# A change to a kernel

A Trainium2 kernel in raw Bass. Each change is traced through the code before it is run; then its result is given, and at the end why.

## The inputs

From the reference program:

~~~python
D_MODEL = 1024
BATCH = 1
SEQ = 512
DEPTH = 1
DEC_BATCH = 8
DEC_SEQ = 8
PAST_LEN = 2048
PAGE_SIZE = 128
ROPE_THETA = 500000.0
EPS = 1e-6
H_A = 8
HKV_A = 2
DH_A = 64
ROT_A = DH_A // 4
H_IDX = 4
D_IDX = 64
ROT_IDX = D_IDX // 4
TOPK_MAX = 256
H_B = 8
DN_B = 64
DR_B = 32
DV_B = 64
D_CQ = 384
D_C = 256
PEER_HEADS = 8
N_KEYS = 128
N_EXPERTS = N_KEYS * N_KEYS
D_KEY = 128
PEER_TOPK = 16
Q_BLOCK = 128
PEER_BLOCK = 128
IN_WIDTHS = (H_A * DH_A, HKV_A * DH_A, HKV_A * DH_A, H_IDX * D_IDX, D_IDX, H_IDX, D_CQ, D_C, DR_B)
IN_OFFSETS = tuple(sum(IN_WIDTHS[:i + 1]) for i in range(len(IN_WIDTHS) - 1))
D_IN = sum(IN_WIDTHS)
D_MIX = H_A * DH_A + H_B * DV_B
kernel_name = "hymba_dsa_mla_peer_step"
_drawn_inputs = setup_inputs
def setup_inputs(seed: int = 0) -> dict:
    key = jax.random.key(seed)
    ks = jax.random.split(key, 32)
    f32 = jnp.float32
    n_pages = PAST_LEN // PAGE_SIZE
    n_used = DEC_BATCH * n_pages
    n_phys = n_used + max(1, n_used // 4)
    def nrm(k, shape, scale=1.0):
        return jax.random.normal(k, shape, f32) * scale
    def gain(k, d):
        return 1.0 + 0.05 * jax.random.normal(k, (d,), f32)
    page_table = jax.random.permutation(ks[7], n_phys)[:n_used].reshape(DEC_BATCH, n_pages).astype(jnp.int32)
    return {
        'x_prompt': nrm(ks[0], (BATCH, SEQ, D_MODEL)),
        'x_sample': nrm(ks[1], (DEC_BATCH, DEC_SEQ, D_MODEL)),
        'cache_a_k': nrm(ks[2], (n_phys, PAGE_SIZE, HKV_A, DH_A)),
        'cache_a_v': nrm(ks[3], (n_phys, PAGE_SIZE, HKV_A, DH_A)),
        'cache_a_kidx': nrm(ks[4], (n_phys, PAGE_SIZE, D_IDX)),
        'cache_b_ckv': nrm(ks[5], (n_phys, PAGE_SIZE, D_C)),
        'cache_b_kpe': nrm(ks[6], (n_phys, PAGE_SIZE, DR_B)),
        'page_table': page_table,
        'g_norm_mix': gain(ks[8], D_MODEL),
        'w_in': nrm(ks[9], (D_MODEL, D_IN), D_MODEL ** -0.5),
        'g_q_a': gain(ks[10], DH_A),
        'g_k_a': gain(ks[11], DH_A),
        'g_k_idx': gain(ks[12], D_IDX),
        'g_cq': gain(ks[13], D_CQ),
        'w_uq': nrm(ks[14], (D_CQ, H_B * (DN_B + DR_B)), D_CQ ** -0.5),
        'g_ckv': gain(ks[15], D_C),
        'w_uk': nrm(ks[16], (D_C, H_B * DN_B), D_C ** -0.5),
        'w_uv': nrm(ks[17], (D_C, H_B * DV_B), D_C ** -0.5),
        'g_q_b': gain(ks[18], DN_B + DR_B),
        'g_k_b': gain(ks[19], DN_B + DR_B),
        'w_out': nrm(ks[20], (D_MIX, D_MODEL), D_MIX ** -0.5),
        'g_norm_ffn': gain(ks[21], D_MODEL),
        'w_peer_q': nrm(ks[22], (D_MODEL, PEER_HEADS * D_KEY), D_MODEL ** -0.5),
        'peer_sub_keys': nrm(ks[23], (PEER_HEADS, 2, N_KEYS, D_KEY // 2), (D_KEY // 2) ** -0.5),
        'peer_u': nrm(ks[24], (N_EXPERTS, D_MODEL), D_MODEL ** -0.5),
        'peer_v': nrm(ks[25], (N_EXPERTS, D_MODEL), PEER_HEADS ** -0.5),
    }
def setup_inputs(seed=0):
    import zlib
    import numpy as np
    out = dict(_drawn_inputs(seed))
    spreads = {}
    factors = {'g_q_a': 3.614, 'g_cq': 3.957, 'g_q_b': 4.176, 'g_k_b': 3.906}
    for name, (base, spread) in spreads.items():
        noise = np.random.default_rng([zlib.crc32(name.encode()), seed]).standard_normal(out[name].shape)
        drawn = base * np.exp(spread * noise) if base else spread * noise
        out[name] = __import__('jax').numpy.asarray(drawn.astype(out[name].dtype))
    for name, factor in factors.items():
        out[name] = (out[name] * factor).astype(out[name].dtype)
    return out
~~~

## The kernel

This version passes the check below. Parts that the changes do not touch are left out, as marked.

~~~python
from contextlib import ExitStack
import concourse.bass as bass
from concourse import mybir
F32 = mybir.dt.float32
I32 = mybir.dt.int32
BF16 = mybir.dt.bfloat16
U32 = mybir.dt.uint32
ALU = mybir.AluOpType
ACT = mybir.ActivationFunctionType
AX = mybir.AxisListType.X
ds = bass.ds
P = 128
D = 1024
SEQ = 512
NB, NT = 8, 8
NTOK = NB * NT
# ... lines 17 to 21 left out
HI, DI = 4, 64
HB, DN, DR, DV = 8, 64, 32, 64
DQK = DN + DR
DCQ, DC = 384, 256
# ... lines 26 to 29 left out
KD = D // P
NTILE = SEQ // P + 1
# ... lines 32 to 42 left out
def program(nc, a, o):
    ctx = ExitStack()
    with ctx:
        def sb(name, shape, dt=F32):
            return ctx.enter_context(nc.sbuf_tensor(name, shape, dt))
        def sem(name):
            return ctx.enter_context(nc.semaphore(name))
        ident = sb("ident", [P, P])
# ... lines 51 to 53 left out
        rope_a = tables[:, SEQ + 384:SEQ + 384 + 16 * NTILE].rearrange("p (s t k) -> p s t k", s=2, t=NTILE)
        rope_b = tables[:, SEQ + 384 + 16 * NTILE:].rearrange("p (s t k) -> p s t k", s=2, t=NTILE)
        g_cols = sb("g_cols", [P, KD + DCQ // P])
# ... lines 57 to 61 left out
        stat = sb("stat", [P, 64])
        xall = sb("xall", [P, NTILE, D])
# ... lines 64 to 96 left out
        w_uq = work.view(DCQ // P, HB * DQK)
        cur = work.view(DIN)
        xn = work.view(D)
        xT = work.view(2, KD, P)
        cqT = work.view(DCQ // P, P)
# ... lines 102 to 104 left out
        cur_sq = [work.view(HA + KVA, DH), work.view(DI), vb[:, NTILE - 1, 0:DCQ], work.view(DC)]
        up_sq = cur[:, 0:2 * HB * DQK]
        ki2 = work.view(2 * DI)
# ... lines 108 to 112 left out
        HBUF_AT = SIZE - 2 * D
        ATT_END = KEPT_END + 11108
        att = Region(KEPT_END, ATT_END)
        s_cur = att.view(2, SEQ)
        P_CUR_AT = att.at
        p_cur = att.view(2, SEQ)
        pT = att.view(2, SEQ)
        o_blk = att.view(2, KD, P)
        assert KTOP_P == P and KTOP_S == 8 * 32
        sel = att.view(3, SEQ)
# ... lines 123 to 125 left out
        early = Region(OT_AT, OT_AT + 4 * D)
        relus = [None, Region(P_CUR_AT, P_CUR_AT + 2 * SEQ).view(HI, 2 * P), early.view(HI, 3 * P), early.view(HI, 4 * P)]
        hbuf = Region(HBUF_AT, HBUF_AT + D).view(D)
        ukT = Region(HBUF_AT, HBUF_AT + D).view(4, DC)
        sk = Region(HBUF_AT + D, SIZE).view(PH * 2, DK // 2)
        after = Region(ATT_END, HBUF_AT)
        g_ffn = after.view(D)
# ... lines 133 to 143 left out
        w_out = after.view(KD, D)
        X_END = 7816
        EXTRA = 6
        ring = [Region(X_END + r * D, KEPT_END).view(D) for r in range(EXTRA)]
        ring.append(tables[:, 0:D])
        ring.append(Region(HBUF_AT + D, SIZE).view(D))
        ring += [Region(W_OUT_PLACE + c * D, W_OUT_PLACE + KD * D).view(D) for c in range(KD)]
# ... lines 151 to 172 left out
        mixer = Region(X_END + EXTRA * D, KEPT_END)
# ... lines 174 to 211 left out
        w_q0 = [X.view(D), X.view(D), ring[0], ring[1], ring[2], ring[EXTRA + 1]]
# ... lines 213 to 221 left out
        h_now = ctx.enter_context(nc.psum_tensor("h_now", [P, D], F32))
        ps = [ctx.enter_context(nc.psum_tensor(f"ps{i}", [P, 512], F32)) if i not in (1, 4) else h_now[:, 512 * (i // 4):512 * (i // 4) + 512] for i in range(8)]
        ident_in = sem("ident_in")
        g_mix_in = sem("g_mix_in")
        const_in = sem("const_in")
        w_in_in = [sem(f"w_in_in{i}") for i in range(4)]
        x0_in = sem("x0_in")
        x_in = sem("x_in")
        weights_in = sem("weights_in")
        x_sum = sem("x_sum")
# ... lines 232 to 238 stand in the diff
        cur_mean = sem("cur_mean")
        cur_root = sem("cur_root")
        cur_normed = sem("cur_normed")
        cur_turned = sem("cur_turned")
        latents_ready = sem("latents_ready")
        up_done = sem("up_done")
        up_ready = sem("up_ready")
        up_mean = sem("up_mean")
        up_root = sem("up_root")
        up_normed = sem("up_normed")
        up_turned = sem("up_turned")
        tile_kept = sem("tile_kept")
        rows_out = sem("rows_out")
        rows_left = sem("rows_left")
        S = {n: sem(n) for n in (
# ... lines 254 to 263 left out
        landed = [sem(f"landed{r}") for r in range(NRING)]
# ... lines 265 to 287 left out
        SHARES = [(38, 54, 3, 4), (100, 160, 2, 3), (167, 184, 1, 2), (258, 275, 1, 2), (362, 480, 3, 5), (480, 496, 1, 2), (SEQ, STEPS, 1, 2)]
        def on_dve(m):
            k = m + LAG
            for k0, k1, part, whole in SHARES:
                if k0 <= k < k1:
                    return m < SEQ and m * part % whole < part
# ... lines 294 to 372 left out
        def unit(n):
# ... lines 374 to 378 left out
            g, c = i // 2, i % 2
            r = slice(64 * c, 64 * c + 64)
# ... lines 381 to 393 stand in the diff
            sp.dma_start(ones[:], a["c_ones"]).then_inc(const_in, 16)
            sp.dma_start(new_keys[:], a["c_new_keys"]).then_inc(const_in, 16)
# ... lines 396 to 398 left out
            def row(name, n):
                return a[name].rearrange("(o d) -> o d", o=1).broadcast_to([P, n])
            sp.dma_start(g_kidx[:], row("g_k_idx", DI)).then_inc(const_in, 16)
            sp.dma_start(g_ckv[:], row("g_ckv", DC)).then_inc(const_in, 16)
            sp.dma_start(g_qk[:, 0, :], row("g_q_b", DQK)).then_inc(const_in, 16)
# ... lines 404 to 409 stand in the diff
                    out = o[f"{dst}_{name}"]
                    rows = out[t * P:(t + 1) * P, :] if dst == "p" else out
# ... lines 412 to 417 stand in the diff
                sp.sem_inc(rows_left, 1)
            sp.wait_ge(cur_normed, NTILE)
# ... lines 420 to 422 left out
            def load_w_out(dst, c0, w, s):
                for k in range(KVA):
                    rows = a["w_out"][k * G * DH:(k + 1) * G * DH, c0:c0 + w].rearrange("(g d) n -> d g n", g=G)
                    sp.dma_start(dst[k * DH:(k + 1) * DH, 0:G, :], rows).then_inc(s, 16)
                sp.dma_start(dst[:, G:, :], a["w_out"][HA * DH:, c0:c0 + w].rearrange("(c p) n -> p c n", p=P)).then_inc(s, 16)
            def load_w_q0(c, s):
                sp.dma_start(w_q0[c % 6][:], a["w_peer_q"][c * P:(c + 1) * P, :]).then_inc(s, 16)
            sp.wait_ge(proj_done, 4 * NTILE)
            sp.dma_start(g_ffn[:], row("g_norm_ffn", D)).then_inc(S["g_ffn_in"], 16)
# ... lines 432 to 434 left out
            load_w_out(w_out, 0, D, S["w_out_in"])
# ... lines 436 to 477 left out
            def y_store(t):
# ... lines 479 to 481 left out
                dst = o["p_y"][t * P:(t + 1) * P, :] if t < NTILE - 1 else o["s_y"]
                sp.dma_start(dst, xall[0:P if t < NTILE - 1 else NTOK, t, :]).then_inc(S["y_out"], 16)
# ... lines 484 to 497 left out
        def _(pool):
            for c in range(KD):
                pool.dma_start(w_in[:, c, :], a["w_in"][c * P:(c + 1) * P, :]).then_inc(w_in_in[c // 2], 16)
# ... lines 501 to 567 left out
        def _(act):
            sc = nc.scalar.activation
            def x_square(t):
                sc(xn[:], xall[:, t, :], ACT.Square, accum_out=stat[:, 0:1]).then_inc(x_sum, 1)
# ... lines 572 to 590 stand in the diff
                for i in range(2):
                    sc(qbT[:, 4 * i:4 * i + 4, cols], ps[i][0:DQK, :].rearrange("p (g k) -> p g k", g=4), ACT.Copy)
                    last = sc(kbT[:, 4 * i:4 * i + 4, cols], ps[6 + i][0:DQK, :].rearrange("p (g k) -> p g k", g=4), ACT.Copy)
# ... lines 594 to 598 left out
                act.wait_ge(up_mean, t + 1)
                sc(stat[:, 32:48], stat[:, 32:48], ACT.Sqrt).then_inc(up_root, 1)
# ... lines 601 to 612 stand in the diff
                sc(ckvT[:], ps[6][:, 0:2 * P].rearrange("p (c k) -> p c k", c=2), ACT.Copy)
                sc(qaT[:, :, cols], ps[0][:].rearrange("p (g k) -> p g k", g=G), ACT.Copy)
# ... lines 615 to 620 left out
                qb2 = qb[:].rearrange("p h d -> p (h d)")
                sc(qb2[:, 0:512], ps[0][:], ACT.Copy)
# ... lines 623 to 630 stand in the diff
            def keep_latents_s():
                act.wait_ge(cur_turned, NTILE)
                for c in range(3):
                    sc(cqT[:, c, :], ps[6][:, c * P:c * P + P], ACT.Copy, scale=g_cols[:, KD + c:KD + c + 1])
# ... lines 635 to 637 left out
            def keep_up_s():
# ... lines 639 to 642 left out
                sc(qiT[:, :, S_COLS], ps[6][:, 256:512].rearrange("p (g k) -> p g k", g=2), ACT.Copy).then_inc(up_ready, 1)
# ... lines 644 to 646 left out
                    last = sc(qbT[:, 4 * i:4 * i + 4, S_COLS], ps[6 + i][0:DQK, :].rearrange("p (g k) -> p g k", g=4), ACT.Copy)
                last.then_inc(tile_kept, 1)
# ... lines 649 to 662 stand in the diff
            def keep_index(i):
                for h in range(HI):
# ... lines 665 to 706 left out
            def norm(t, junk):
                hold(act, S["mixed"], 2 * t + 2)
                sc(junk, xall[:, t, :], ACT.Square, accum_out=stat[:, 40:41]).then_inc(x_sum, 1)
# ... lines 710 to 734 left out
            for n in range(NU):
                blk, kind, nk, q, keys, values, chunk, col, scale = unit(n)
                act.wait_ge(S["biased"], n + 1)
                hold(act, S["p_turned"], n - 1)
                sc(p_cur[:, n % 2, 0:nk], s_cur[:, n % 2, 0:nk], ACT.Exp, scale=scale, bias=stat[:, 2 + n % 2:3 + n % 2],
# ... lines 740 to 804 left out
            def mixer_b(b):
# ... lines 806 to 830 left out
                sc(s_s[:], s_s[:], ACT.Exp, scale=DQK ** -0.5).then_inc(S["b_exped"], 1)
# ... lines 832 to 849 left out
            def index_rows():
                for q in range(5):
                    yield
                    act.wait_ge(S["i_rows"], q + 1)
                    src = ps[3 + 2 * (q % 2)][0:NTOK, :]
                    if q < 4:
                        in_order = i_row[0:NTOK, 0:PAST].rearrange("t (p j) -> t j p", j=PART)
                        sc(in_order[:, 4 * q:4 * q + 4, :], src.rearrange("t (j p) -> t j p", j=4), ACT.Copy).then_inc(S["i_kept"], 1)
                    else:
                        sc(i_row[0:NTOK, PAST:PAST + NT], src[:, 0:NT], ACT.Copy).then_inc(S["i_kept"], 1)
# ... lines 860 to 879 left out
            def mixer_a(b):
# ... lines 881 to 897 left out
                sc(sa_s[:], sa_s[:], ACT.Exp, scale=DH ** -0.5).then_inc(S["a_exped"], 1)
# ... lines 899 to 906 left out
            def latent():
# ... lines 908 to 913 left out
                act.drain()
# ... lines 915 to 927 left out
            for k in range(STEPS):
# ... lines 929 to 934 left out
                if 0 <= m < NCOLS:
# ... lines 936 to 939 left out
                    if not on_dve(m):
                        act.wait_ge(landed[r], landing["v", t, n])
                        sc(ring[r][:], ring[r][:], ACT.Copy, scale=wts[:, t % 2, n:n + 1]).then_inc(S["v_scaled"], 1)
# ... lines 943 to 947 left out
        def _(dve):
            v = nc.vector
            def settle():
                dve.drain()
            def rope(x, n, half, tab, t):
                shape = [P, n, half]
                cos = tab[:, 0, t:t + 1, :].broadcast_to(shape)
                sin = tab[:, 1, t:t + 1, :].broadcast_to(shape)
                x1, x2 = x[:, :, 0:half], x[:, :, half:2 * half]
                tmp = [rt[:, i, 0:n * half].rearrange("p (n k) -> p n k", n=n) for i in range(4)]
# ... lines 958 to 964 left out
                settle()
            def x_norm(t):
# ... lines 967 to 975 stand in the diff
                for sq, (c0, w) in zip(cur_sq, at_cols):
                    x = cur[:, c0:c0 + w]
# ... lines 978 to 986 left out
                v.tensor_scalar(stat[:, 27:28], stat[:, 27:28], 1.0 / DCQ, EPS, ALU.mult, ALU.add)
                v.tensor_scalar(stat[:, 28:29], stat[:, 28:29], 1.0 / DC, EPS, ALU.mult, ALU.add).then_inc(cur_mean, 1)
                dve.wait_ge(cur_root, t + 1)
                v.reciprocal(stat[:, 16:29], stat[:, 16:29])
                settle()
                heads = cur[:, 0:640].rearrange("p (h d) -> p h d", d=DH)
                v.tensor_tensor(heads, heads, stat[:, 16:26].unsqueeze(2).broadcast_to([P, 10, DH]), ALU.mult)
                v.tensor_scalar(cur[:, OCQ:OCQ + DCQ], cur[:, OCQ:OCQ + DCQ], stat[:, 27:28], None, ALU.mult)
# ... lines 995 to 998 left out
                v.tensor_tensor(heads[:, 0:HA], heads[:, 0:HA], g_heads[:, 0:1, :].broadcast_to([P, HA, DH]), ALU.mult)
                v.tensor_tensor(heads[:, HA:], heads[:, HA:], g_heads[:, 1:2, :].broadcast_to([P, KVA, DH]), ALU.mult)
# ... lines 1001 to 1003 left out
                rope(cur[:, OKPE:OKPE + DR].unsqueeze(1), 1, 16, rope_b, t)
                last = v.tensor_copy(ki2[:].rearrange("p (a d) -> p a d", a=2), cur[:, OKI:OKI + DI].unsqueeze(1).broadcast_to([P, 2, DI]))
                if t < NTILE - 1:
                    dve.wait_ge(tile_kept, t + 1)
                    last = v.tensor_copy(kb[:, :, DN:DQK], cur[:, OKPE:OKPE + DR].unsqueeze(1).broadcast_to([P, HB, DR]))
                last.then_inc(cur_normed, 1)
            def norm_up(t):
                dve.wait_ge(up_ready, t + 1)
# ... lines 1012 to 1022 left out
                v.reciprocal(stat[:, 32:32 + n], stat[:, 32:32 + n])
                settle()
                for i, x in reversed(list(enumerate(both))):
# ... lines 1026 to 1040 stand in the diff
            seen = [causal[:, 384 - i * P:384 - i * P + (i + 1) * P] for i in range(4)]
            def sum_index(i):
                dve.wait_ge(S["idx_relu"], HI * i)
# ... lines 1044 to 1048 left out
            def diagonals():
                for h in range(HI):
                    last = v.tensor_scalar(w_diag[0:NTOK, h, :], ident[0:NTOK, 0:NTOK], wi[0:NTOK, 4, h:h + 1], (HI * DI) ** -0.5, ALU.mult, ALU.mult)
                last.then_inc(S["w_diag"], 1)
            sum_index(1)
            def mix_add(t, banks):
                for j, bank in enumerate(banks):
                    dve.wait_ge(S["o_up"], 2 * t + 2 if t < 2 else 4 + KD)
                    x1 = xall[:, t, 512 * j:512 * j + 512]
                    v.tensor_tensor(x1, x1, ps[bank][:], ALU.add).then_inc(S["mixed"], 1)
            def norm(t):
                yield
                dve.wait_ge(x_sum, NTILE + t + 1)
                v.tensor_scalar(stat[:, 41:42], stat[:, 40:41], 1.0 / D, EPS, ALU.mult, ALU.add).then_inc(x_mean, 1)
# ... lines 1063 to 1065 left out
                v.reciprocal(stat[:, 43:44], stat[:, 42:43])
                settle()
                v.scalar_tensor_tensor(hbuf[:], xall[:, t, :], stat[:, 43:44], g_ffn[:], ALU.mult, ALU.mult).then_inc(S["h_row"], 1)
# ... lines 1069 to 1072 left out
            def out(n):
                blk, kind, nk, q, keys, values, chunk, col, scale = unit(n)
# ... lines 1075 to 1078 left out
            def invert(n):
                dve.wait_ge(S["exped"], n + 1)
                v.reciprocal(stat[:, 6 + n % 2:7 + n % 2], stat[:, 4 + n % 2:5 + n % 2])
# ... lines 1082 to 1085 left out
            def choose_experts(t, h0=0, h1=PH):
# ... lines 1087 to 1091 left out
                def top16(values, indices, scores, n):
                    half = n // 2
                    for x in range(n):
                        v.max(values(x)[:, 0:8], scores(x))
                        if x == half - 1:
# ... lines 1097 to 1099 left out
                    for x in range(n):
                        v.max_index(indices(x)[:, 0:8], values(x)[:, 0:8], scores(x))
                        if x == half - 1:
# ... lines 1103 to 1105 left out
                    for x in range(n):
                        v.match_replace(scores(x), values(x)[:, 0:8], scores(x), TAKEN)
                        if x == half - 1:
# ... lines 1109 to 1111 left out
                    for x in range(n):
                        v.max(values(x)[:, 8:16], scores(x))
                        if x == half - 1:
# ... lines 1115 to 1117 left out
                    for x in range(n):
                        v.max_index(indices(x)[:, 8:16], values(x)[:, 8:16], scores(x))
                        if x == half - 1:
# ... lines 1121 to 1125 left out
                for i0, i1, w, at in ((0, 4, TK, 0), (4, TK, 4, 4 * TK)):
                    n = i1 - i0
                    v.tensor_tensor(cand[:, h0:h1, at:at + n * w].rearrange("p h (i j) -> p h i j", i=n), sv[:, h0:h1, 0, i0:i1].unsqueeze(3).broadcast_to([P, heads, n, w]),
                                    sv[:, h0:h1, 1, 0:w].unsqueeze(2).broadcast_to([P, heads, n, w]), ALU.add)
# ... lines 1130 to 1152 left out
                for half in range(2):
                    place = cib[:, half, h0:h1].rearrange("p h k -> p (h k)").unsqueeze(2).broadcast_to([P, heads * TK, TK])
                    v.tensor_tensor(hot[:, h0 * TK:h1 * TK], place, iota16_b.unsqueeze(1).broadcast_to([P, heads * TK, TK]), ALU.is_equal)
# ... lines 1156 to 1158 left out
                    v.tensor_tensor(hot4, hot4, sif[:, h0:h1, half, :].unsqueeze(2).broadcast_to([P, heads, TK, TK]), ALU.mult)
                    settle()
                    yield
                    v.tensor_reduce(esel[:, half, h0:h1], hot4, AX, ALU.add)
# ... lines 1163 to 1166 left out
                v.tensor_tensor(cv[:, h0:h1], cv[:, h0:h1], m_gate[:, h0:h1].unsqueeze(2).broadcast_to([P, heads, TK]), ALU.subtract).then_inc(S["f_centered"], 1)
                yield
                v.scalar_tensor_tensor(experts[:, t, h0 * TK:h1 * TK].unsqueeze(1), esel[:, 0:1, h0:h1].rearrange("p a h k -> p a (h k)"), float(NK),
# ... lines 1170 to 1177 left out
                v.reciprocal(m_gate[:, h0:h1], m_gate[:, h0:h1])
                settle()
                v.tensor_tensor(gates[:, t, h0 * TK:h1 * TK].rearrange("p (h k) -> p h k", h=heads), cv[:, h0:h1], m_gate[:, h0:h1].unsqueeze(2).broadcast_to([P, heads, TK]), ALU.mult)
# ... lines 1181 to 1183 left out
            for n in range(NU):
                blk, kind, nk, q, keys, values, chunk, col, scale = unit(n)
# ... lines 1186 to 1190 left out
                v.tensor_scalar(stat[:, 2 + n % 2:3 + n % 2], stat[:, n % 2:n % 2 + 1], -scale, None, ALU.mult).then_inc(S["biased"], 1)
# ... lines 1192 to 1235 left out
            def mixer_b(b):
# ... lines 1237 to 1273 left out
                v.tensor_scalar(m_diag[0:NTOK, :], ident[0:NTOK, 0:NTOK], stat[0:NTOK, 20:21], None, ALU.mult).then_inc(S["bm_diag"], 1)
# ... lines 1275 to 1277 left out
                v.tensor_tensor(s_s[:], s_s[:], ps[2][:, P:P + NTOK].unsqueeze(1).broadcast_to([P, NPG + 1, NTOK]), ALU.subtract).then_inc(S["b_centered"], 1)
# ... lines 1279 to 1291 left out
            def index():
# ... lines 1293 to 1295 left out
                for b in range(NB):
# ... lines 1297 to 1301 left out
                    v.scalar_tensor_tensor(w_relu[:, NPG:, :], ps[5][:, 0:HI * NT].unsqueeze(1), 0.0, w, ALU.max, ALU.mult).then_inc(S["i_evac"], 1)
# ... lines 1303 to 1421 left out
            def mixer_a(b):
                for j in range(12):
                    for i, (g0, g1) in enumerate(((0, 8), (8, 16), (16, 17))):
                        if j == (5, 9, 11)[i]:
                            n = g1 - g0
                            dve.wait_ge(S["a_scored"], 3 * b + i + 1)
                            m = sel_s[:, g0:g1, b * NT:(b + 1) * NT].unsqueeze(2).broadcast_to([P, n, HA, NT])
# ... lines 1429 to 1438 left out
                v.tensor_scalar(a_diag[0:NTOK, :], ident[0:NTOK, 0:NTOK], stat[0:NTOK, 22:23], None, ALU.mult).then_inc(S["am_diag"], 1)
# ... lines 1440 to 1442 left out
                v.tensor_tensor(sa_s[:], sa_s[:], ps[5][:, 0:NTOK].unsqueeze(1).broadcast_to([P, NPG + 1, NTOK]), ALU.subtract).then_inc(S["a_centered"], 1)
# ... lines 1444 to 1450 left out
                v.reciprocal(stat[0:NTOK, 23:24], ps[3][0:NTOK, P:P + 1])
# ... lines 1452 to 1456 left out
            def mix_sample():
# ... lines 1458 to 1460 left out
                for j, bank in enumerate((3, 5)):
                    x1 = xall[:, NTILE - 1, 512 * j:512 * j + 512]
                    v.tensor_tensor(x1, x1, ps[bank][:], ALU.add).then_inc(S["mixed"], 1)
                yield
            def y_add(t):
# ... lines 1466 to 1468 left out
                for j, bank in enumerate((3, 5)):
                    n = P if t < NTILE - 1 else NTOK
                    x1 = xall[0:n, t, 512 * j:512 * j + 512]
# ... lines 1472 to 1482 left out
            for k in range(STEPS):
# ... lines 1484 to 1499 left out
                if 0 <= m < NCOLS and on_dve(m):
# ... lines 1501 to 1504 left out
                    v.scalar_tensor_tensor(xall[:, t, :], ring[r][:], wts[:, t % 2, n:n + 1], xall[:, t, :], ALU.mult, ALU.add).then_inc(S["v_mixed"], 1)
# ... lines 1506 to 1514 left out
            v.tensor_tensor(accT[:, :, 0:NTOK], accT[:, :, 0:NTOK], accT[:, :, NTOK:2 * NTOK], ALU.add).then_inc(S["accT_s"], 1)
            all_of(y_add(NTILE - 1))
# ... lines 1517 to 1530 stand in the diff
                for c in range(k0, k1):
                    last = te.matmul(ps[2 + i][:, 0:w], xT[:, t % 2, c, :], w_in[:, c, c0:c0 + w], start=(c == 0), stop=(c == KD - 1))
                if k1 == KD:
                    last.then_inc(proj_done, 1)
            def turn_cur(t):
                pe.wait_ge(cur_normed, t + 1)
                pe.wait_ge(tile_kept, t + 1)
                for g in range(G):
                    te.transpose(ps[0][:, g * P:(g + 1) * P], cur[:, g * P:(g + 1) * P], ident[:])
                te.transpose(ps[1][:, 0:P], cur[:, OKA:OKA + P], ident[:])
                for c in range(3):
                    te.transpose(ps[1][:, (c + 1) * P:(c + 2) * P], cur[:, OCQ + c * P:OCQ + (c + 1) * P], ident[:])
                for c in range(2):
                    te.transpose(ps[6][:, c * P:(c + 1) * P], cur[:, OCKV + c * P:OCKV + (c + 1) * P], ident[:])
                te.transpose(ps[6][:, 2 * P:3 * P], ki2[:], ident[:])
                for c in range(2):
                    last = te.transpose(ps[7][:, c * P:(c + 1) * P], cur[:, OQI + c * P:OQI + (c + 1) * P], ident[:])
                last.then_inc(cur_turned, 1)
            def up(t):
# ... lines 1550 to 1555 left out
                    te.matmul(ps[6][:], ckvT[:, c, :], w_uk[:, c, :], start=(c == 0), stop=(c == 1))
                for c in range(2):
                    last = te.matmul(ps[7][:], ckvT[:, c, :], w_uv[:, c, :], start=(c == 0), stop=(c == 1))
# ... lines 1559 to 1566 stand in the diff
                    last = te.transpose(ps[6 + h // 4][0:DQK, (h % 4) * P:(h % 4 + 1) * P], kb[:, h, :], ident[:])
                last.then_inc(up_turned, 1)
            def project(t):
                pe.wait_ge(xT_ready, t + 2)
                project_group(t + 1, 0)
                if t:
                    turn_qk(t - 1)
                project_group(t + 1, 1)
                turn_cur(t)
# ... lines 1576 to 1584 stand in the diff
                pe.wait_ge(tile_kept, NTILE)
                for c in range(3):
                    te.transpose(ps[6][:, c * P:(c + 1) * P], cur[:, OCQ + c * P:OCQ + (c + 1) * P], ident[:])
                te.transpose(ps[6][:, 3 * P:], ki2[:], ident[:])
                for g in range(G):
                    last = te.transpose(ps[7][:, g * P:(g + 1) * P], cur[:, g * P:(g + 1) * P], ident[:])
                last.then_inc(cur_turned, 1)
            def up_s():
# ... lines 1593 to 1597 left out
                for c in range(2):
                    last = te.transpose(ps[6][:, 256 + c * P:256 + (c + 1) * P], cur[:, OQI + c * P:OQI + (c + 1) * P], ident[:])
                last.then_inc(up_done, 1)
            def turn_q_s():
                pe.wait_ge(up_normed, NTILE)
# ... lines 1603 to 1609 stand in the diff
                for i, (c0, w) in enumerate(group_cols(DIN)):
# ... lines 1611 to 1619 stand in the diff
                for h in range(HI):
                    if i == 1:
                        pe.wait_ge(cur_ready, 4 * (NTILE - 1) + h + 1)
# ... lines 1623 to 1630 left out
            def prepare():
# ... lines 1632 to 1638 left out
                for i in range(2):
                    hold(pe, S["qabs_ready"], i)
                    for h in range(4):
                        for c in range(2):
                            last = te.transpose(ps[6 + h // 2][0:DN, (h % 2) * DC + c * P:(h % 2) * DC + (c + 1) * P], w_uk[:, c, (4 * i + h) * DN:(4 * i + h + 1) * DN], ident[:])
# ... lines 1644 to 1656 left out
                for h in range(PH):
                    last = te.transpose(ps[6 + h // 4][:, (h % 4) * P:(h % 4 + 1) * P], sk[:, 2 * h:2 * h + 2, :].rearrange("p a d -> p (a d)"), ident[:])
                last.then_inc(S["sk_turned"], 1)
            def score(n):
                blk, kind, nk, q, keys, values, chunk, col, scale = unit(n)
                te.matmul(ps[n % 2][:, 0:nk], q, keys, start=True, stop=True).then_inc(S["scored"], 1)
            def attend(n):
                blk, kind, nk, q, keys, values, chunk, col, scale = unit(n)
# ... lines 1665 to 1669 left out
            def turn_o(blk):
# ... lines 1671 to 1678 left out
                for c in range(KD):
                    last = te.transpose(ps[6 + c // 4][:, (c % 4) * P:(c % 4 + 1) * P], o_blk[:, blk % 2, c, :], ident[:])
# ... lines 1681 to 1697 left out
            def score_keys(j, bank):
                for x in range(4):
                    h, half = 4 * (j // 2) + x, j % 2
                    r = slice(64 * half, 64 * half + 64)
                    last = te.matmul(ps[bank][:, x * P:(x + 1) * P], qpT[r, h, :], skT[r, h, :], start=True, stop=True)
                last.then_inc(S["routed"], 1)
            def first_route():
                pe.wait_ge(S["h_row"], 1)
                pe.wait_ge(S["oT_ready"], 3)
                for c in range(KD):
                    last = te.transpose(ps[6 + c // 4][:, (c % 4) * P:(c % 4 + 1) * P], hbuf[:, c * P:(c + 1) * P], ident[:])
# ... lines 1709 to 1735 left out
            for n in range(NU):
# ... lines 1737 to 1739 left out
                for k in range(blk + 1):
                    last = te.transpose(ps[2 + n % 2][:, k * P:(k + 1) * P], p_cur[:, n % 2, k * P:(k + 1) * P], ident[:])
# ... lines 1742 to 1762 left out
            def route(t, packed=False):
# ... lines 1764 to 1766 left out
                for c in range(KD):
                    last = te.transpose(ps[3 + 2 * (c // 4)][:, (c % 4) * P:(c % 4 + 1) * P], hbuf[:, c * P:(c + 1) * P], ident[:])
# ... lines 1769 to 1793 left out
            def mixer_b(b):
                n0 = (NPG + 1) * b
                cols = slice(b * NT, (b + 1) * NT)
                for q in range(NPG + 4):
# ... lines 1798 to 1801 left out
                    if 0 <= g <= NPG:
                        dst = ps[0][:, 3 * P:3 * P + NTOK].rearrange("p (h t) -> p h t", h=HB)
# ... lines 1804 to 1829 left out
                te.transpose(ps[2][0:NTOK, 0:P], m_s[:], ident[:]).then_inc(S["bm_turned"], 1)
# ... lines 1831 to 1852 left out
            def index():
                for b in range(NB):
# ... lines 1855 to 1865 left out
                    for g in range(NPG + 1):
                        dst = (ps[3][:, g * 32:g * 32 + 32] if g < NPG else ps[5][:, 0:32]).rearrange("p (h t) -> p h t", h=HI)
# ... lines 1868 to 1872 left out
            def index_rows():
                pe.wait_ge(S["i_summed"], NB)
                for q, (g0, n) in enumerate(group_cols(NPG + 1, 4)):
                    hold(pe, S["i_kept"], q - 1)
                    for g in range(n):
                        last = te.transpose(ps[3 + 2 * (q % 2)][0:NTOK, g * P:(g + 1) * P], i_all[:, g0 + g, :], ident[:])
# ... lines 1879 to 1881 left out
            def chosen_keys():
# ... lines 1883 to 1886 left out
                for q in range(2):
                    for g in range(8):
                        last = te.transpose(ps[3 + 2 * q][:, g * NTOK:(g + 1) * NTOK], i_row[0:NTOK, (8 * q + g) * P:(8 * q + g + 1) * P], ident[0:NTOK, 0:NTOK])
# ... lines 1890 to 1892 left out
                te.transpose(ps[3][0:NT, 0:NTOK], news_of(), ident[0:NTOK, 0:NTOK]).then_inc(S["i_back"], 1)
# ... lines 1894 to 1897 left out
            def mixer_a(b):
# ... lines 1899 to 1901 left out
                for q in range(6):
# ... lines 1903 to 1914 left out
                    if q < 5:
# ... lines 1916 to 1920 left out
                        for g in range(n):
                            last = te.transpose(ps[3][:, g * P:(g + 1) * P], k_s[:, g0 + g, :], ident[:])
# ... lines 1923 to 1927 left out
                te.transpose(ps[3][0:NTOK, 0:P], a_m[:], ident[:]).then_inc(S["am_turned"], 1)
# ... lines 1929 to 1946 left out
                te.transpose(ps[5][:, 0:NTOK], oa_s[0:NTOK, :], ident[0:NTOK, 0:NTOK]).then_inc(S["ao_turned"], 1)
# ... lines 1948 to 1969 left out
            def y_turn(t):
# ... lines 1971 to 1982 left out
                for c in range(KD):
                    last = te.transpose(ps[3 + 2 * (c // 4)][0:n, (c % 4) * P:(c % 4 + 1) * P], accT[:, c, 0:n], ident[:])
# ... lines 1985 to 1993 left out
            for k in range(STEPS):
                m = k - LAG - 1
                if 0 <= m < NCOLS and not on_dve(m):
# ... lines 1997 to 2005 left out
                    for c in range(KD):
                        last = te.matmul(ps[6 + c // 4][:, (c % 4) * P:(c % 4 + 1) * P], ring[r][:, c * P:(c + 1) * P], ident[:], is_transpose=True,
# ... lines 2008 to 2012 left out
_INS = ["x_prompt", "x_sample", "cache_a_k", "cache_a_v", "cache_a_kidx", "cache_b_ckv", "cache_b_kpe", "page_table",
        "g_norm_mix", "w_in", "g_q_a", "g_k_a", "g_k_idx", "g_cq", "w_uq", "g_ckv", "w_uk", "w_uv", "g_q_b", "g_k_b",
        "w_out", "g_norm_ffn", "w_peer_q", "peer_sub_keys", "peer_u", "peer_v"]
_OUTS = [("p_y", (SEQ, D)), ("s_y", (NTOK, D)),
         ("p_a_k", (SEQ, 128)), ("p_a_v", (SEQ, 128)), ("p_a_kidx", (SEQ, DI)), ("p_b_ckv", (SEQ, DC)), ("p_b_kpe", (SEQ, DR)),
         ("s_a_k", (NTOK, 128)), ("s_a_v", (NTOK, 128)), ("s_a_kidx", (NTOK, DI)), ("s_b_ckv", (NTOK, DC)), ("s_b_kpe", (NTOK, DR))]
_SHAPES = [(1, SEQ, D), (NB, NT, D), (1, SEQ, KVA, DH), (1, SEQ, KVA, DH), (1, SEQ, DI), (1, SEQ, DC), (1, SEQ, DR),
           (NB, NT, KVA, DH), (NB, NT, KVA, DH), (NB, NT, DI), (NB, NT, DC), (NB, NT, DR)]
def shape_constants():
# ... lines 2022 to 2024 left out
    pos[:NTILE - 1] = np.arange(SEQ, dtype=f).reshape(NTILE - 1, P)
    pos[NTILE - 1, :NTOK] = np.tile(PAST + np.arange(NT, dtype=f), NB)
    def rope(n_rot):
        half = n_rot // 2
        inv = (f(THETA) ** (-np.arange(half, dtype=f) * f(2.0) / f(n_rot))).astype(f)
        ang = (pos[:, :, None] * inv[None, None, :]).astype(f)
        tab = np.stack([np.cos(ang), np.sin(ang)]).astype(f)
        return np.ascontiguousarray(tab.transpose(2, 0, 1, 3))
    j = np.arange(SEQ + 384)[None, :] - 384
# ... lines 2034 to 2037 left out
    return {"c_ones": np.ones((P, P), f), "c_new_keys": new_keys, "c_new_rows": new_rows, "c_eighth": (np.arange(P) % (PAGE // 16)).astype(f).reshape(P, 1), "c_iota16": np.tile(np.arange(TK, dtype=f), (P, 1)),
            "c_ident": np.eye(P, dtype=f), "c_rope_a": rope(16), "c_rope_b": rope(32), "c_causal": causal}
def kernel(**inputs):
    import numpy as _np
# ... lines 2042 to 2044 left out
    nc = _bacc.Bacc("TRN2", target_bir_lowering=False, num_devices=1)
    arrays, aps = {}, {}
# ... lines 2047 to 2052 stand in the diff
    outs = {n: nc.dram_tensor("out_" + n, s, _mybir.dt.float32, kind="ExternalOutput").ap() for n, s in _OUTS}
    program(nc, aps, outs)
    r = _run(nc, [{"in_" + n: x for n, x in arrays.items()}], core_ids=[0]).results[0]
    return tuple(r["out_" + n].reshape(s) for (n, _), s in zip(_OUTS, _SHAPES))
~~~

## The check

Each version is built for the chip and then run in the instruction-level simulator with its race detector on. The run must end, and the outputs must be finite and agree with the reference within bounds. A version can fail by a data race, a semaphore race, a deadlock, NaN or inf, wrong values, a read of memory that it has not written, or a refusal by the build. The simulator fills memory that was never written with NaN and refuses most reads of bytes that still belong to an earlier tile.

## Change 1, to the kernel above

~~~diff
--- before.py
+++ after.py
@@ -232,7 +232,7 @@
         x_mean = sem("x_mean")
         x_root = sem("x_root")
         x_normed = sem("x_normed")
-        x_turned = sem("x_turned")
+        xT_in = sem("xT_in")
         xT_ready = sem("xT_ready")
         proj_done = sem("proj_done")
         cur_ready = sem("cur_ready")
@@ -381,13 +381,13 @@
             return blk, kind, nk, qaT[r, g, rows], kaT[r, 0:nk], [va[:, k, c * DH:(c + 1) * DH] for k in range(blk + 1)], g, 64 * c, DH ** -0.5
         @block.sync
         def _(sp):
+            def load_xT(t):
+                sp.dma_start(xT[:, t % 2, :, :].rearrange("p c k -> p (c k)"), a["x_turned"][t * P:(t + 1) * P, :]).then_inc(xT_in, 16)
+            load_xT(0)
+            sp.dma_start(g_cols[:, 0:KD], a["g_norm_mix"]).then_inc(g_mix_in, 16)
+            sp.dma_start(g_cols[:, KD:], a["g_cq"]).then_inc(g_mix_in, 16)
             sp.dma_start(xall[:, 0, :], a["x_prompt"][0, 0:P, :]).then_inc(x0_in, 16)
             sp.dma_start(ident[:], a["c_ident"]).then_inc(ident_in, 16)
-            sp.dma_start(ki2[0:KD, :], a["g_norm_mix"].rearrange("(c p) -> c p", p=P)).then_inc(g_mix_in, 16)
-            sp.dma_start(ki2[KD:KD + DCQ // P, :], a["g_cq"].rearrange("(c p) -> c p", p=P)).then_inc(g_mix_in, 16)
-            sp.dma_start(xall[:, 1:4, :], a["x_prompt"][:, P:, :].rearrange("a (t p) d -> p (a t) d", p=P)).then_inc(x_in, 16)
-            for half in range(2):
-                sp.dma_start(xall[NTOK * half:NTOK * (half + 1), 4, :], a["x_sample"].rearrange("a t d -> (a t) d")).then_inc(x_in, 16)
             sp.dma_start(rope_a[:], a["c_rope_a"]).then_inc(const_in, 16)
             sp.dma_start(rope_b[:], a["c_rope_b"]).then_inc(const_in, 16)
             sp.dma_start(causal[:], a["c_causal"]).then_inc(const_in, 16)
@@ -404,6 +404,12 @@
             sp.dma_start(g_qk[:, 1, :], row("g_k_b", DQK)).then_inc(const_in, 16)
             sp.dma_start(g_heads[:, 0, :], row("g_q_a", DH)).then_inc(const_in, 16)
             sp.dma_start(g_heads[:, 1, :], row("g_k_a", DH)).then_inc(const_in, 16)
+            sp.wait_ge(w_in_in[2], 32)
+            load_xT(1)
+            sp.wait_ge(w_in_in[3], 32)
+            sp.dma_start(xall[:, 1:4, :], a["x_prompt"][:, P:, :].rearrange("a (t p) d -> p (a t) d", p=P)).then_inc(x_in, 16)
+            for half in range(2):
+                sp.dma_start(xall[NTOK * half:NTOK * (half + 1), 4, :], a["x_sample"].rearrange("a t d -> (a t) d")).then_inc(x_in, 16)
             def store(t, dst):
                 n = P if dst == "p" else NTOK
                 for name, c0, w in (("a_k", OKA, 128), ("a_v", OVA, 128), ("a_kidx", OKI, DI), ("b_ckv", OCKV, DC), ("b_kpe", OKPE, DR)):
@@ -412,6 +418,9 @@
                     sp.dma_start(rows, cur[0:n, c0:c0 + w]).then_inc(rows_out, 16)
             sp.sem_inc(rows_left, 1)
             for t in range(NTILE - 1):
+                if t + 2 < NTILE:
+                    sp.wait_ge(proj_done, 4 * (t + 1))
+                    load_xT(t + 2)
                 sp.wait_ge(cur_normed, t + 1)
                 store(t, "p")
                 sp.wait_ge(rows_out, 16 * 5 * (t + 1))
@@ -572,19 +581,15 @@
             def x_scale(t):
                 act.wait_ge(x_mean, t + 1)
                 sc(stat[:, 2:3], stat[:, 1:2], ACT.Sqrt).then_inc(x_root, 1)
-            def keep_x(t):
-                act.wait_ge(x_turned, t + 1)
-                for c in range(KD):
-                    last = sc(xT[:, t % 2, c, :], ps[c // 4][:, (c % 4) * P:(c % 4 + 1) * P], ACT.Copy, scale=g_cols[:, c:c + 1])
-                last.then_inc(xT_ready, 1)
             def keep_projected(t):
+                act.wait_ge(x_normed, t + 1)
                 for i, (c0, w) in enumerate(group_cols(DIN)):
                     act.wait_ge(proj_done, 4 * t + i + 1)
                     src, dst = ps[2 + i][:, 0:w], cur[:, c0:c0 + w]
                     if i == 0:
                         src = src.rearrange("p (k g d) -> p k g d", k=KVA, g=G)
                         dst = dst.rearrange("p (g k d) -> p k g d", k=KVA, g=G)
-                    sc(dst, src, ACT.Copy).then_inc(cur_ready, 1)
+                    sc(dst, src, ACT.Copy, scale=stat[:, 56 + t:57 + t]).then_inc(cur_ready, 1)
             def keep_qk(t):
                 cols = slice(t * P, (t + 1) * P)
                 act.wait_ge(up_turned, t + 1)
@@ -601,12 +606,12 @@
             def project(t):
                 cols = slice(t * P, (t + 1) * P)
                 root_cur(t)
-                if t + 2 < NTILE:
-                    x_square(t + 2)
+                if t == 0:
+                    act.wait_ge(x_in, 48)
+                x_square(t + 1)
                 if t:
                     keep_qk(t - 1)
-                if t + 2 < NTILE:
-                    x_scale(t + 2)
+                x_scale(t + 1)
                 act.wait_ge(cur_turned, t + 1)
                 for c in range(3):
                     sc(cqT[:, c, :], ps[1][:, P + c * P:2 * P + c * P], ACT.Copy, scale=g_cols[:, KD + c:KD + c + 1])
@@ -623,8 +628,6 @@
                 sc(qb2[:, 512:768], ps[1][:, 0:256], ACT.Copy)
                 sc(kb[:, :, 0:DN], ps[6][:].rearrange("p (h d) -> p h d", h=HB), ACT.Copy)
                 sc(vb[:, t, :], ps[7][:], ACT.Copy).then_inc(up_ready, 1)
-                if t + 2 < NTILE:
-                    keep_x(t + 2)
                 root_up(t)
                 keep_projected(t + 1)
             S_COLS = slice(SAMP, SAMP + P)
@@ -649,14 +652,7 @@
             act.wait_ge(x0_in, 16)
             x_square(0)
             x_scale(0)
-            act.wait_ge(g_mix_in, 33)
-            sc(g_cols[:], ps[7][:, 0:KD + DCQ // P], ACT.Copy)
-            act.drain()
-            keep_x(0)
-            act.wait_ge(x_in, 48)
-            x_square(1)
-            x_scale(1)
-            keep_x(1)
+            act.wait_ge(g_mix_in, 32)
             keep_projected(0)
             for t in range(NTILE - 1):
                 project(t)
@@ -967,9 +963,10 @@
                 dve.wait_ge(x_sum, t + 1)
                 v.tensor_scalar(stat[:, 1:2], stat[:, 0:1], 1.0 / D, EPS, ALU.mult, ALU.add).then_inc(x_mean, 1)
                 dve.wait_ge(x_root, t + 1)
-                v.reciprocal(stat[:, 3:4], stat[:, 2:3])
-                settle()
-                v.tensor_scalar(xn[:], xall[:, t, :], stat[:, 3:4], None, ALU.mult).then_inc(x_normed, 1)
+                v.reciprocal(stat[:, 56 + t:57 + t], stat[:, 2:3]).then_inc(x_normed, 1)
+            def scale_x(t):
+                dve.wait_ge(xT_in, 16 * (t + 1))
+                v.tensor_tensor(xT[:, t % 2, :, :], xT[:, t % 2, :, :], g_cols[:, 0:KD].unsqueeze(2).broadcast_to([P, KD, P]), ALU.mult).then_inc(xT_ready, 1)
             def norm_cur(t):
                 dve.wait_ge(cur_ready, 4 * (t + 1))
                 at_cols = ((0, 640), (OKI, DI), (OCQ, DCQ), (OCKV, DC))
@@ -1026,15 +1023,17 @@
                     v.tensor_tensor(x[:], x[:], stat[:, 32 + HB * i:40 + HB * i].unsqueeze(2).broadcast_to([P, HB, DQK]), ALU.mult)
                 settle()
                 v.tensor_tensor(qb[:], qb[:], g_qk[:, 0:1, :].broadcast_to([P, HB, DQK]), ALU.mult).then_inc(up_normed, 1)
+            dve.wait_ge(g_mix_in, 32)
+            scale_x(0)
             x_norm(0)
-            dve.wait_ge(x_turned, 1)
-            x_norm(1)
+            scale_x(1)
             dve.wait_ge(const_in, NCONST)
             v.tensor_tensor(g_qk[:, 0, :], g_qk[:, 0, :], g_qk[:, 1, :], ALU.mult).then_inc(tile_kept, 1)
             for t in range(NTILE - 1):
                 norm_cur(t)
+                x_norm(t + 1)
                 if t + 2 < NTILE:
-                    x_norm(t + 2)
+                    scale_x(t + 2)
                 norm_up(t)
             norm_cur(NTILE - 1)
             rows = [sel[:, i - 1, 0:(i + 1) * P] for i in range(1, 4)]
@@ -1517,14 +1516,6 @@
         @block.tensor
         def _(pe):
             te = nc.tensor
-            pe.wait_ge(ident_in, 16)
-            pe.wait_ge(g_mix_in, 32)
-            te.transpose(ps[7][:, 0:KD + DCQ // P], ki2[0:KD + DCQ // P, :], ident[0:KD + DCQ // P, 0:KD + DCQ // P]).then_inc(g_mix_in, 1)
-            def turn_x(t):
-                pe.wait_ge(x_normed, t + 1)
-                for c in range(KD):
-                    last = te.transpose(ps[c // 4][:, (c % 4) * P:(c % 4 + 1) * P], xn[:, c * P:(c + 1) * P], ident[:])
-                last.then_inc(x_turned, 1)
             def project_group(t, i, k0=0, k1=KD):
                 c0, w = group_cols(DIN)[i]
                 pe.wait_ge(cur_ready, 4 * (t - 1) + i + 1)
@@ -1559,8 +1550,6 @@
                 last.then_inc(up_done, 1)
             def turn_qk(t):
                 pe.wait_ge(up_normed, t + 1)
-                if t + 2 < NTILE:
-                    pe.wait_ge(xT_ready, t + 3)
                 for h in range(HB):
                     te.transpose(ps[h // 4][0:DQK, (h % 4) * P:(h % 4 + 1) * P], qb[:, h, :], ident[:])
                 for h in range(HB):
@@ -1576,9 +1565,6 @@
                 project_group(t + 1, 2, 0, KD // 2)
                 up(t)
                 project_group(t + 1, 2, KD // 2, KD)
-                if t + 2 < NTILE:
-                    pe.wait_ge(up_ready, t + 1)
-                    turn_x(t + 2)
                 project_group(t + 1, 3)
             def turn_cur_s():
                 pe.wait_ge(cur_normed, NTILE)
@@ -1603,7 +1589,6 @@
                 for h in range(HB):
                     last = te.transpose(ps[6 + h // 4][0:DQK, (h % 4) * P:(h % 4 + 1) * P], qb[:, h, :], ident[:])
                 last.then_inc(up_turned, 1)
-            turn_x(0)
             pe.wait_ge(xT_ready, 1)
             for c in range(KD):
                 pe.wait_ge(w_in_in[c // 2], 32)
@@ -1611,9 +1596,8 @@
                     last = te.matmul(ps[2 + i][:, 0:w], xT[:, 0, c, :], w_in[:, c, c0:c0 + w], start=(c == 0), stop=(c == KD - 1))
                     if c == KD - 1:
                         last.then_inc(proj_done, 1)
-                if c == KD - 3:
-                    turn_x(1)
             pe.wait_ge(weights_in, 48)
+            pe.wait_ge(ident_in, 16)
             for t in range(NTILE - 1):
                 project(t)
             def score_index(i):
@@ -2047,6 +2031,10 @@
     for name in _INS:
         arrays[name] = _np.ascontiguousarray(inputs[name])
     arrays["page_table"] = _np.ascontiguousarray(_np.repeat(arrays["page_table"].T, P // NPG, axis=0))
+    x = _np.concatenate([arrays["x_prompt"].reshape(SEQ, D), arrays["x_sample"].reshape(NTOK, D), arrays["x_sample"].reshape(NTOK, D)])
+    arrays["x_turned"] = _np.ascontiguousarray(x.reshape(NTILE, P, KD, P).transpose(0, 3, 2, 1)).reshape(NTILE * P, D)
+    for name in ("g_norm_mix", "g_cq"):
+        arrays[name] = _np.ascontiguousarray(arrays[name].reshape(-1, P).T)
     arrays.update(shape_constants())
     for name, x in arrays.items():
         aps[name] = nc.dram_tensor("in_" + name, x.shape, _mybir.dt.from_np(x.dtype), kind="ExternalInput").ap()
~~~

### Trace

1. The hunks, in order.
 - Semaphores: `x_turned` goes and `xT_in` comes, one semaphore for all loads.
 - SP head: `load_xT(0)` fills `xT[:, 0]`. The gains go straight into `g_cols`. The `x_in` loads leave this place.
 - SP after constants: wait for `w_in_in[2]`, `load_xT(1)`, wait for `w_in_in[3]`, then the three `x_in` loads.
 - SP store loop: `load_xT(t + 2)` after `proj_done >= 4 * (t + 1)`.
 - ACT: `keep_x` is removed. `keep_projected` waits for `x_normed` and scales by `stat[:, 56 + t]`. `project` squares tile t+1. The prologue is shortened.
 - DVE: `x_norm` ends at the reciprocal. `scale_x` multiplies `xT` in place by `g_cols`. The call order changes.
 - PE: the gain transpose, `turn_x`, the `xT_ready` wait in `turn_qk` and the `up_ready` wait are removed. The `ident_in` wait moves.
 - Host: a new array `x_turned`, and turned gains.

2. Host layout. `x` has 512 + 64 + 64 = 640 rows. `x.reshape(5,128,8,128).transpose(0,3,2,1)` has axes t, feature within chunk, chunk, token. Rows `t*P:(t+1)*P` therefore give partition = feature, free = (c, k), which matches `xT[:, t % 2, c, k]`. The gain `reshape(-1, P).T` gives `[128, 8]` and `[128, 3]`, matching `g_cols[:, 0:KD]` and `g_cols[:, KD:]`. `aps` is built over `arrays.items()` after both, so `a["x_turned"]` exists. Shapes close.

3. Arithmetic. Is moving the row norm past the matmul legal? The projection is linear, and the output partition of `ps[2 + i]` is the token, so the per-partition scale `stat[:, 56 + t:57 + t]` is 1/rms of that token. The feature gain sits on partition p, chunk c of `xT`, which is what `g_cols[:, 0:KD].unsqueeze(2)` gives. Columns 56 to 60 lie inside the 64-wide `stat`. The printed uses of other columns do not reach them; omitted lines may use more.

4. `stat` handshakes. ACT writes column 0 in `x_square(t)`. DVE waits `x_sum >= t+1`, reads it and writes column 1 with `x_mean`. ACT reads column 1 only after that and writes column 2 with `x_root`. DVE reads column 2 and raises `x_normed`. `x_square(t+1)` comes after ACT's `x_mean >= t+1` wait, so column 0 has been read. `x_scale(t+1)` rewrites column 2 only after `x_mean >= t+2`, which DVE raises after the reciprocal; `keep_projected(t)` has also waited for `x_normed`. The dropped `settle()` has no later DVE reader of that column in the printed code. Closed.

5. Deadlock for t = 0. DVE does `scale_x(0)`, `x_norm(0)`, `scale_x(1)`, constants, `norm_cur(0)`. ACT does square and scale 0, then `keep_projected(0)` after `x_normed >= 1` and `proj_done`. PE needs `xT_ready >= 1` and the `w_in` loads. Then `root_cur(0)` meets `norm_cur(0)`, and ACT waits `x_in >= 48`, whose loads wait only on `w_in_in[3]`. The Pool queue issues those loads with no printed wait. `x_norm(1)` needs `x_square(1)`, which precedes `x_scale(1)`. `scale_x(2)` needs `xT_in >= 48`; `load_xT(2)` needs `proj_done >= 4`, reached already. No cycle.

6. Middle and last trips. At t = 2, SP loads tile 4 after `proj_done >= 12`, into slot 0, last read by tile 2. DVE scales it after `norm_cur(2)` and `x_norm(3)`. PE `project(3)` waits `xT_ready >= 5`. At t = 3 neither SP nor DVE loads or scales; ACT still makes `x_square(4)`, and DVE `x_norm(4)`. `x_sum` ends at 5, as `norm` expects with `NTILE + t + 1`. Slot reuse is ordered by completed matmuls. Closed.

7. PSUM after the removals. `turn_x` was the user of banks 0 and 1 that needed `xT_ready` in `turn_qk`. Now `turn_qk(t)` waits `up_normed >= t+1`, and `norm_up` waits `up_ready >= t+1`, which ACT raises after emptying banks 0, 1, 6 and 7. `turn_cur` waits `tile_kept >= t+1`, raised after `keep_qk`. The first transpose using `ident` is now in `project(0)`, after `pe.wait_ge(ident_in, 16)`. Closed.

8. `xT_in` counts. Writer increments: each `load_xT` gives 16, all on one semaphore. Waits: `dve.wait_ge(xT_in, 16 * (t + 1))`, so 16 for tile 0, 32 for tile 1. Can a later load be in flight while an earlier one is not finished? Between `load_xT(0)` and `load_xT(1)` SP has only `sp.wait_ge(w_in_in[2], 32)` printed. That counts two Pool-issued `w_in` loads, which say nothing of `load_xT(0)`. SP itself never waits on `xT_in`, and those loads do not depend on DVE. Lines 396 to 398 are left out, but they sit among constant loads and are unchanged, so they cannot name the new semaphore.

9. Does issue order on one queue rescue it? The Trainium skill's DMA page says completion is not FIFO per issuing engine, and that with two DMAs in flight on one semaphore the wait for the earlier can pass on the later one's engine increments. The simple bound: load 0 at 15 and load 1 at 1 gives 16, but DVE first waits for `g_mix_in` at 32, whose two DMAs SP issued behind load 0. Each engine's increment lands after its earlier writes, so that wait excludes this for `scale_x(0)`.

10. The same test on the next pair. `load_xT(2)` is issued after `proj_done >= 4`. That proves tile 0 was projected, hence `xT_in >= 16` was seen, but not that load 1 has landed: the tile 0 matmuls need only `xT_ready >= 1`. DVE's wait for 32 can be met by increments of loads 1 and 2. From `load_xT(3)` on, SP has first waited on `rows_out` for stores issued behind the load before, so that load is covered.

11. Contrast with the other counts: `const_in` is waited at `NCONST`, `x_in` at its full 48, `g_mix_in` at its full 32, and each `w_in_in[i]` at its full 32. Those waits cover every increment of the semaphore, so no ambiguity arises. `rows_out` is waited by SP before the next store. `xT_in` alone has partial thresholds with a later load not ordered behind the wait.

12. Weighing. Layout, norm, PSUM and slot reuse close. The open fault is the threshold of 32 on `xT_in` while the next load may already increment it. The consequent early read of `xT` is a data race too, but it follows from the ambiguous wait, so the semaphore is met first. The pacing by `w_in` makes a real mishap unlikely in time, so a checker that orders DMAs of one queue might let it through. The forecast is a semaphore race at `scale_x`'s wait.

Verdict before the run: it fails with a semaphore race (chance of passing: 24 in 100).

### Result

The version failed with a semaphore race.

~~~text
SemaphoreRace: DVE (I-8297) waits for semaphore $114 xT_in >= 32, which can be met by SP (I-72) (incremented it to 32) and also by SP (I-79) (incremented it to 48): on hardware the wait may pass after either.
~~~

## Trying a fix

Step 10 names this fault: DVE's wait for 32 on `xT_in` is `scale_x(1)`; I-72 and I-79 are `load_xT(1)` and `load_xT(2)`. A repair must issue each load only after the previous one's full count. Waiting inside `load_xT` also orders step 8's first pair and all later ones.

~~~diff
--- before.py
+++ after.py
@@ -383,4 +383,6 @@
         def _(sp):
             def load_xT(t):
+                if t:
+                    sp.wait_ge(xT_in, 16 * t)
                 sp.dma_start(xT[:, t % 2, :, :].rearrange("p c k -> p (c k)"), a["x_turned"][t * P:(t + 1) * P, :]).then_inc(xT_in, 16)
             load_xT(0)
~~~

With the wait in `load_xT`, load t starts only after `xT_in` has reached 16 * t, so its increment is ordered after every increment that an earlier DVE threshold counts. No semaphore is added and the final count stays 80. SP waits only for loads it has already issued, whose issue needs nothing later, so no new cycle arises. The remaining risk is a second fault in left-out lines, such as another use of `stat` columns 56 to 60. Chance of passing: 85 in 100.

The patched version passed the check.

The run confirms that waiting inside `load_xT` cures the race; the patched version was not run on a chip. "A repair must issue each load only after the previous one's full count" is too strong: one semaphore per `xT` slot, or SP waiting until DVE has passed the earlier threshold, would also do by the ordering rule. Given up is any overlap of two `load_xT` transfers. The change's layout and scaling stay.

## Why change 1 failed

An increment that a wait did not count is safe when it is ordered after that wait or after the increments it counted; here `load_xT(2)`'s was neither. The Trainium skill's DMA page gives the reason: early engine completions of a later DMA can fill an earlier one's count. Before the change no DMA wrote `xT`: ACT's `keep_x` did, and raised `xT_ready` afterwards. By that page a chip could multiply a partly landed `xT`; this was not run on a chip.

The trace in hindsight. Step 10 decided it. Steps 8 and 9 put the pair of loads 0 and 1 first; the message does not name that pair, and the run got past its wait. The patched version orders it too. Step 5 is false in "whose loads wait only on `w_in_in[3]`": SP passes `w_in_in[2]` >= 32 first as well, and the no-cycle finding stands. Step 7 is inexact at t = 0: there `tile_kept` is raised by DVE's `g_qk` multiply, not after `keep_qk`; its finding stands. Step 12's "unlikely in time" was a guess. The result settles the doubt whether the checker lets these two DMAs of one queue through: it does not.

To carry over. When successive DMA loads share one semaphore and the consumer waits on rising partial totals, check that each next load is issued only after the wait for the previous total has passed, or after that total has been reached. A proof that an older tile was consumed does not cover the load between.
